# A change to a kernel

A Trainium2 kernel in Tile. Each change is traced through the code before it is run; then its result is given, and at the end why.

## The inputs

From the reference program:

~~~python
D_MODEL = 1024
BATCH = 1
SEQ = 256
DEPTH = 2
N_META = 16
HEAD_DIM = 64
N_Q_HEADS = 8
N_KV_HEADS = 2
GROUP = N_Q_HEADS // N_KV_HEADS
ATTN_WIDTH = N_Q_HEADS * HEAD_DIM
KV_WIDTH = N_KV_HEADS * HEAD_DIM
WINDOW = 128
BLOCK = 128
CONV_CH = D_MODEL // 2
CONV_WIDTH = 31
N_BUCKETS = 32
MAX_DISTANCE = 128
D_FF = 2816
N_EXPERTS = 8
TOP_K = 2
D_EXPERT = 1408
N_DENSE = (DEPTH + 1) // 2
N_MOE = DEPTH // 2
ALPHA = (2 * DEPTH) ** 0.25
BETA = (8 * DEPTH) ** -0.25
LN_EPS = 1e-5
Q_END = ATTN_WIDTH
K_END = Q_END + KV_WIDTH
V_END = K_END + KV_WIDTH
GLU_END = V_END + 2 * CONV_CH
GA_END = GLU_END + D_MODEL
GC_END = GA_END + D_MODEL
IN_WIDTH = GC_END
GRID_W = 64
CTX_LEN = 256
N_MIXERS = 2
N_HEADS = 16
HEAD_DIM_2 = D_MODEL // N_HEADS
NA_KH = 8
NA_KW = 16
NA_QCB = NA_KW
NA_KCB = 2 * NA_KW
WA_KV_HEADS = 4
WA_GROUPS = N_HEADS // WA_KV_HEADS
WA_WINDOW = 128
WA_BLOCK = 128
FFN_RES = 0.5
ROPE_BASE = 10000.0
N_MOD = 9
ALPHA_2 = (2 * DEPTH) ** 0.25
NEG_INF = -1e30
def setup_inputs(seed=0):
    out = dict(first_inputs(seed))
    for name, value in second_inputs(seed + 1).items():
        if name != "x":
            out[name + "_2"] = value
    return out
def setup_inputs(seed=0):
    import zlib
    import numpy as np
    out = dict(_drawn_inputs(seed))
    spreads = {}
    factors = {'conv_b': 4.659,
     'conv_ln_g': 14.112,
     'conv_ln_b': 26.286,
     'sinks': 23.664,
     'ctx_2': 121.39,
     'b_mod_2': 7.934,
     'na_rpb_2': 64.0,
     'wa_sinks_2': 143.894,
     'rel_bias': 2.817,
     'c_ctx_2': 3.21}
    for name, (base, spread) in spreads.items():
        noise = np.random.default_rng([zlib.crc32(name.encode()), seed]).standard_normal(out[name].shape)
        drawn = base * np.exp(spread * noise) if base else spread * noise
        out[name] = __import__('jax').numpy.asarray(drawn.astype(out[name].dtype))
    for name, factor in factors.items():
        out[name] = (out[name] * factor).astype(out[name].dtype)
    return out
~~~

## The kernel

This version passes the check below. Parts that the changes do not touch are left out, as marked.

~~~python
import functools
import itertools
import math
from contextlib import ExitStack, contextmanager, nullcontext
import numpy as np
import concourse.bass as bass
import concourse.tile as tile
from concourse import mybir
from concourse._compat import with_exitstack
from concourse.masks import make_identity
F32 = mybir.dt.float32
F32R = mybir.dt.float32r
# ... lines 13 to 15 left out
OP = mybir.AluOpType
PSUM = bass.MemoryType.PSUM
AX = mybir.AxisListType.X
P = 128
D = 1024
KD = D // P
SEQ = 256
N_META = 16
L = N_META + SEQ
CTX = 256
W2 = SEQ + CTX
LAT, CT = N_META, L
# ... lines 28 to 45 left out
PAR = [("emb_ln_g", D), ("emb_ln_b", D), ("ln1_g", 2 * D), ("ln1_b", 2 * D), ("ln2_g", 2 * D), ("ln2_b", 2 * D),
       ("conv_b", 2 * CONV_CH), ("conv_ln_g", 2 * CONV_CH), ("conv_ln_b", 2 * CONV_CH), ("c_2", D), ("c_ctx_2", D),
       ("ln_g_2", 6 * D), ("ln_b_2", 6 * D)]
# ... lines 49 to 110 left out
class Net:
    def __init__(self, ctx, tc, a):
        self.tc, self.nc, self.a = tc, tc.nc, a
        self.cp = ctx.enter_context(tc.tile_pool(name="const", bufs=1))
        self.raws = ctx.enter_context(tc.tile_pool(name="raws", bufs=1))
# ... lines 116 to 118 left out
    xtb = 3
# ... lines 120 to 123 left out
    def pool(self, name, **kw):
        return self.tc.tile_pool(name=name, bufs=1, reuse_waits="tile", **kw)
    @contextmanager
    def weights(self, parts):
        with ExitStack() as es:
            if parts > 2:
                wx = es.enter_context(self.pool("wx"))
                self.turns = itertools.cycle([(self.wp, 2), (wx, parts - 2)] + [(self.wp, 2)] * (parts == 3))
            else:
                self.turns = itertools.cycle([(self.wp, 2)])
            yield
    def unit(self, src, kc, ncol):
        nc = self.nc
        raw = self.raws.tile([P, kc, ncol], F32, name="raw", tag="raw", bufs=4)
        nc.sync.dma_start(out=raw, in_=src)
        wp, bufs = next(self.turns)
        w = wp.tile([P, 2, kc, ncol], F32R, name="wt", tag="wt", bufs=bufs)
        nc.scalar.activation(w[:, 0], raw, AF.Copy)
        nc.vector.tensor_sub(w[:, 1], raw, w[:, 0])
        return w[:, 0], w[:, 1]
    def wslice(self, w, k0, kc, c0, n):
        return w[k0 * P:(k0 + kc) * P, c0:c0 + n].rearrange("(k p) n -> p k n", p=P)
    def mm_ps(self):
        return self.pm.tile([P, 512], F32, name="mm", tag="mm", bufs=self.nmm)
    def tr_ps(self):
        return self.ps.tile([P, 512], F32, name="tr", tag="tr", bufs=2)
    def x_ps(self, tag, bufs=1):
        return self.px.tile([P, 512], F32, name=tag, tag=tag, bufs=bufs)
    def back_ps(self):
        return self.x_ps(*next(self.backs)) if self.backs else self.tr_ps()
# ... lines 154 to 160 left out
    def main_banks(self, n):
        self.nmm = n
        with self.pool(f"mm{n}", space=PSUM) as self.pm:
            yield
    @contextmanager
    def banks(self, name):
        with self.pool(name, space=PSUM) as self.px:
            yield
# ... lines 169 to 174 left out
        pt = self.mm_ps()
# ... lines 176 to 180 left out
    def linear(self, w, col0, ncols, u, c0, n, evac, kc=KD, step=256):
        for c in range(0, ncols, step):
            nn = min(step, ncols - c)
            wt = self.unit(self.wslice(w, 0, kc, col0 + c, nn), kc, nn)
            for m in range(nn // P):
                evac(c // P + m, self.prod(wt, m, u, c0, n, kc))
            self.fill()
    def split(self, src, hi, lo, scale=1.0):
        nc = self.nc
        nc.scalar.activation(hi, src, AF.Copy, scale=scale)
        if scale == 1.0:
            nc.vector.tensor_sub(lo, src, hi)
        else:
            nc.vector.scalar_tensor_tensor(lo, src, scale, hi, op0=OP.mult, op1=OP.subtract)
    def stats(self, src, n, f):
        st = self.ln.tile([P, 2, 6], F32, name="st", tag="st", bufs=4)
# ... lines 197 to 199 left out
    def moments(self, st, n, f):
        nc = self.nc
        mv = self.ln.tile([P, 3], F32, name="mv", tag="mv", bufs=4)
        nc.vector.bn_aggr(out=mv[:n, 0:2], in_=st[:n, :f // 512].rearrange("p a b -> p (a b)"))
        nc.vector.tensor_scalar(mv[:n, 1:2], mv[:n, 1:2], EPS, None, op0=OP.add)
        nc.gpsimd.tensor_tensor(mv[:n, 2:3], mv[:n, 1:2], self.mhalf[:n], op=OP.pow)
        return mv
    def center(self, xt, mv, n, f):
        nc = self.nc
        nc.vector.tensor_scalar(xt[:n, :f], xt[:n, :f], mv[:n, 0:1], mv[:n, 2:3],
                                op0=OP.subtract, op1=OP.mult)
    def to_tokens(self, r, cols, n, kc):
        nc = self.nc
        xt = self.ln.tile([P, kc * P], F32, name="xt", tag="xt", bufs=self.xtb)
        pts = []
        for h in range(kc // 4):
            pt = self.tr_ps()
            for k in range(4):
                nc.tensor.transpose(pt[:n, k * P:(k + 1) * P], r[:, 4 * h + k, cols:cols + n], self.ident)
            nc.scalar.activation(xt[:n, h * 512:(h + 1) * 512], pt[:n], AF.Copy)
            pts.append(pt)
        st = self.stats(lambda i: pts[i][:n], n, kc * P)
        self.center(xt, self.moments(st, n, kc * P), n, kc * P)
        return xt
    def to_features(self, xs, toks, kc, evac, later=None):
# ... lines 225 to 227 left out
        for k in range(kc):
# ... lines 229 to 231 left out
            for (t0, n), xt in zip(toks, xs):
                self.nc.tensor.transpose(pt[:, o + t0 - b0:o + t0 - b0 + n], xt[:n, k * P:(k + 1) * P],
# ... lines 234 to 245 left out
    def affine_out(self, g, b, ga, ba, u, ra, c0, n):
        nc = self.nc
        sl = slice(c0, c0 + n)
        def evac(k, pt):
            t = self.ln.tile([P, 272], F32, name="ut", tag="ut", bufs=2)[:, :n]
# ... lines 251 to 253 left out
        def later(k, pt):
            if k % 3 == 2:
                nc.vector.tensor_scalar(ra[:, k, sl], pt, ga[:, k:k + 1], ba[:, k:k + 1], op0=OP.mult, op1=OP.add)
# ... lines 257 to 259 left out
    def consts(self):
        self.ident = self.cp.tile([P, P], F32, name="ident")
        make_identity(self.nc, self.ident)
        self.mhalf = self.cp.tile([P, 1], F32, name="mhalf")
        self.nc.vector.memset(self.mhalf, -0.5)
    def params(self):
        nc, cp, a = self.nc, self.cp, self.a
# ... lines 267 to 270 left out
        self.cols = cp.tile([P, n], F32, name="cols")
        self.colsA = cp.tile([P, n], F32, name="colsA")
        nc.sync.dma_start(out=self.cols, in_=a["par"])
        self.sk1 = cp.tile([P, 2, NH1], F32, name="sk1")
        nc.scalar.dma_start(out=self.sk1.rearrange("p a b -> p (a b)"),
                            in_=bass.AP(tensor=a["sinks"].tensor, offset=a["sinks"].offset, ap=[[0, P], [1, 16]]))
        self.sk2 = cp.tile([P, NH2], F32, name="sk2")
        nc.scalar.dma_start(out=self.sk2,
                            in_=bass.AP(tensor=a["wa_sinks_2"].tensor, offset=a["wa_sinks_2"].offset, ap=[[0, P], [1, 16]]))
    def scaled_params(self, pool):
        nc, a = self.nc, self.a
        hc = self.cp.tile([P, 2, 2, KC], F32, name="hc")
        self.half = hc
        for i in range(2):
            for j, nm in enumerate(("conv_ln_g", "conv_ln_b")):
                nc.vector.tensor_scalar(hc[:, i, j], self.col(nm, 4 * i, 4), 0.5, None, op0=OP.mult)
        self.dw = pool.tile([P, 2, KC, CONV_W], F32, name="dw")
        dw = self.dw.rearrange("p i k j -> p (i k j)")
        nc.sync.dma_start(out=dw, in_=a["taps"])
        nc.vector.tensor_scalar(dw, dw, 0.5, None, op0=OP.mult)
    def col(self, name, i=0, n=KD, scaled=False):
        c = self.at[name] + i
        return (self.colsA if scaled else self.cols)[:, c:c + n]
    def silu_c(self):
        nc, cp, tc = self.nc, self.cp, self.tc
        s = cp.tile([P, KD, 32], F32, name="csilu")
        nc.vector.memset(s, 0.0)
        for t, nm in enumerate(("c_2", "c_ctx_2")):
            th = cp.tile([P, KD], F32, name=f"ct{t}")
            nc.scalar.activation(th, self.col(nm), AF.Tanh, scale=0.5)
            nc.vector.scalar_tensor_tensor(th, th, 1.0, self.col(nm), op0=OP.add, op1=OP.mult)
# ... lines 302 to 307 stand in the diff
        QW = 1536
        for qd in range(NMOD * D // QW):
            pt = self.wm_ps()
            for k in range(KD):
                raw = pool.tile([P, QW], F32, name="wm", tag="wm", bufs=self.nwm)
                nc.sync.dma_start(out=raw, in_=a["w_mod_2"][i, k * P:(k + 1) * P, qd * QW:(qd + 1) * QW])
                for j in range(4):
                    nc.tensor.matmul(pt[32 * j:32 * j + 32, :384], s[:, k, :], raw[:, j * 384:(j + 1) * 384],
                                     start=k == 0, stop=k == KD - 1, tile_position=(0, 32 * j))
                if k < KD - 1:
                    yield
            ev = pool.tile([P, 384], F32, name="wme", tag="wme", bufs=2)
            nc.scalar.activation(ev, pt[:, :384], AF.Copy)
            for t in range(2):
                with self.tc.issue_after(self.bias_read.ins) if qd + 6 * i < 4 else nullcontext():
# ... lines 323 to 328 stand in the diff
        rows = rows[:72, :3 * P].rearrange("r (t c) -> r t c", c=P)
        nc.gpsimd.dma_start(out=rows[:, 0:2], in_=md[i].rearrange("t (r c) -> r t c", c=P))
        nc.gpsimd.dma_start(out=rows[:, 2], in_=a["b_mod_2"][i].rearrange("(r c) -> r c", c=P))
        pt = self.tr_ps()
        for t in range(2):
            nc.vector.tensor_add(rows[:, t], rows[:, t], rows[:, 2])
            nc.tensor.transpose(pt[:, t * P:t * P + 72], rows[:, t], self.ident[:72, :72])
# ... lines 336 to 341 stand in the diff
                self.mods = None
    def mcol(self, i, t, j):
        return self.mod[:, i, t, j * KD:(j + 1) * KD]
    def modulated(self, i, t, js, g, b, nm):
        nc = self.nc
        G = self.cp.tile([P, KD], F32, name=f"G{nm}")
        B = self.cp.tile([P, KD], F32, name=f"B{nm}")
        sh, sc = self.mcol(i, t, js), self.mcol(i, t, js + 1)
        if g is None:
            nc.vector.tensor_scalar(G, sc, 1.0, None, op0=OP.add)
            return G, sh
        nc.vector.scalar_tensor_tensor(G, sc, 1.0, g, op0=OP.add, op1=OP.mult)
        nc.vector.scalar_tensor_tensor(B, sc, 1.0, b, op0=OP.add, op1=OP.mult)
        nc.vector.tensor_add(B, B, sh)
        return G, B
    def bias1_in(self, bp):
        nc, a = self.nc, self.a
        self.bias_in = []
        for nm, src, shape in (("oh", "onehot", [N_BUCKETS, WB]), ("rb", "rel_bias", [N_BUCKETS, NH1]),
                               ("mask1", "mask1", [P, 432])):
            t = bp.tile(shape, F32, name=nm)
            nc.scalar.dma_start(out=t, in_=a[src])
            self.bias_in.append(t)
    def bias1(self, pool, bp):
        nc, a, tc = self.nc, self.a, self.tc
        oh, rb, mask = self.bias_in
        B = pool.tile([P, NH1, 432], F32, name="bias1")
        pt = self.tr_ps()
# ... lines 370 to 383 left out
    def embed(self):
# ... lines 385 to 387 left out
        for i, (t0, n) in enumerate(TOK1):
            xt = self.ln.tile([P, D], F32, name="xt", tag="xt", bufs=self.xtb)
            nc.sync.dma_start(out=xt[:n], in_=a["meta_tokens"] if i == 0 else x[:, i - 1])
            xs.append(xt)
# ... lines 392 to 394 left out
        for (t0, n), xt in zip(TOK1, xs):
            mv = self.moments(self.stats(lambda i: xt[:n, i * 512:(i + 1) * 512], n, D), n, D)
            todo.append((xt, mv, n, D))
            if len(todo) > 1:
                self.center(*todo.pop(0))
        nc.vector.tensor_scalar(self.colsA, self.cols, ALPHA, None, op0=OP.mult)
        self.center(*todo.pop(0))
        return xs
    def attention1(self, i, pool, q, kT, vtok, B, o):
        nc = self.nc
        tiles = [(0, 16, 16, 0), (16, 128, 144, 16), (144, 128, 272, 160)]
        for q0, n, nk, b0 in tiles[i:]:
            for g in range(NKV1):
                S, m, rs = [], pool.tile([P, 4], F32, name="m1", tag="m1", bufs=2), \
                    pool.tile([P, 8], F32, name="rs1", tag="rs1", bufs=2)
                for hh in range(4):
# ... lines 411 to 414 left out
                    nc.tensor.matmul(sp[:n, :nk], q[po:po + HD, h // 2, q0:q0 + n], kT[po:po + HD, var, :nk],
                                     start=True, stop=True)
                    sb = pool.tile([P, L], F32, name="sb", tag="sb", bufs=6)
                    nc.vector.tensor_tensor_reduce(out=sb[:n, :nk], in0=sp[:n, :nk], in1=B[:n, h, b0:b0 + nk],
                                                   scale=1.0, scalar=self.sk1[:n, i, h:h + 1], op0=OP.add,
# ... lines 420 to 423 left out
                nc.vector.tensor_scalar(m[:n], m[:n], -1.0, None, op0=OP.mult)
# ... lines 425 to 430 left out
                pm = self.tr_ps()
                nch = (nk - 16) // P
                pts = []
                for hh in range(4):
                    nc.vector.tensor_scalar(S[hh][:n, :nk], S[hh][:n, :nk], rs[:n, 4 + hh:5 + hh], None, op0=OP.mult)
# ... lines 436 to 438 left out
                if nch:
                    for hh in range(4):
                        pb = self.tr_ps()
# ... lines 442 to 445 left out
                        nc.scalar.activation(PTb[:, :nch].rearrange("p a b -> p (a b)"), pb[:, :nch * P], AF.Copy)
                        pts.append(PTb)
                for hp in range(2):
# ... lines 449 to 457 left out
                    self.split(po_[:, :n], o[0][:, 2 * g + hp, q0:q0 + n], o[1][:, 2 * g + hp, q0:q0 + n])
                self.fill()
    def mixer1(self, i, pool, hA, u, B):
# ... lines 461 to 464 left out
        q, acc = hA[:, 0:4, CT:CT + L], hA[:, 4:8, CT:CT + L]
# ... lines 466 to 468 left out
        def kv_evac(m, pt):
            if m == 0:
                nc.scalar.activation(kT[:, 0], pt, AF.Copy)
                nc.vector.tensor_copy(kT[0:HD, 1], pt[HD:P])
                nc.vector.tensor_copy(kT[HD:P, 1], pt[0:HD])
            else:
                nc.scalar.activation(vT, pt, AF.Copy)
                tp = self.tr_ps()
# ... lines 477 to 482 left out
        for c in range(2):
            def val_evac(m, pt):
                nc.scalar.activation(hp[:, 2 * c + m, PAD:], pt, AF.Copy)
            def gate_evac(m, pt):
# ... lines 487 to 489 left out
                nc.vector.scalar_tensor_tensor(h, th, 1.0, h, op0=OP.add, op1=OP.mult)
# ... lines 491 to 493 left out
        def q_evac(m, pt):
            nc.scalar.activation(q[:, m, c0:c0 + n], pt, AF.Copy, scale=HD ** -0.5)
# ... lines 496 to 499 left out
        for s in range(2):
            def g_evac(m, pt):
                nc.scalar.activation(gt[s][:, m, c0:c0 + n], pt, AF.Tanh, scale=0.5)
            self.linear(w, 1792 + s * D, D, u, c0, n, g_evac)
        for k in range(KC):
            ac = acc[:, k, c0:c0 + n]
            nc.vector.tensor_scalar(ac, hp[:, k, c0:c0 + n], self.dw[:, i, k, 0:1], self.col("conv_b", 4 * i + k, 1),
                                    op0=OP.mult, op1=OP.add)
            for j in range(1, CONV_W):
                nc.vector.scalar_tensor_tensor(ac, hp[:, k, c0 + j:c0 + j + n], self.dw[:, i, k, j:j + 1], ac,
                                               op0=OP.mult, op1=OP.add)
        cT = [self.V[0][:, 4 * s:4 * s + 4, CT:CT + L] for s in range(2)]
        def conv_evac(k, pt):
# ... lines 513 to 515 left out
            nc.vector.tensor_scalar(y, pt, self.col("conv_ln_g", 4 * i + k, 1), self.col("conv_ln_b", 4 * i + k, 1),
                                    op0=OP.mult, op1=OP.add)
            nc.vector.scalar_tensor_tensor(y, th, 1.0, y, op0=OP.add, op1=OP.mult)
            self.split(y, cT[0][:, k, c0:c0 + n], cT[1][:, k, c0:c0 + n], scale=0.5)
        self.norm(acc, c0, toks, conv_evac, kc=KC)
        mix = self.V
        def pa_evac(m, pt):
            g = gt[0][:, m, c0:c0 + n]
            nc.vector.scalar_tensor_tensor(g, g, 1.0, pt, op0=OP.add, op1=OP.mult)
        def pc_evac(m, pt):
            ga, g = gt[0][:, m, c0:c0 + n], gt[1][:, m, c0:c0 + n]
            nc.vector.scalar_tensor_tensor(g, g, 1.0, pt, op0=OP.add, op1=OP.mult)
            nc.vector.tensor_add(g, g, ga)
            self.split(g, mix[0][:, m, c0:c0 + n], mix[1][:, m, c0:c0 + n], scale=0.5)
        self.linear(a["w_attn_proj"][i], 0, D, o, c0, n, pa_evac, kc=4, step=512)
        self.linear(a["w_conv_proj"][i], 0, D, cT, c0, n, pc_evac, kc=4, step=512)
# ... lines 532 to 534 left out
        self.linear(a["w_out"][i], 0, D, mix, c0, n, r_evac)
    def swiglu(self, pool, wa, ca, wv, cv, wd, u, c0, n, out_evac, parts=PARTS, scale_by=None, hbufs=10):
        nc = self.nc
        for pi, (f0, fn) in enumerate(parts):
            hid = []
            for c in range(0, fn, 2):
                m2 = min(2, fn - c)
                ua = self.unit(self.wslice(wa, 0, KD, ca + (f0 + c) * P, m2 * P), KD, m2 * P)
                uv = self.unit(self.wslice(wv, 0, KD, cv + (f0 + c) * P, m2 * P), KD, m2 * P)
# ... lines 544 to 555 left out
                self.fill(1 + (c == 2))
            for c in range(0, D, 256):
                wt = self.unit(self.wslice(wd, f0, fn, c, 256), fn, 256)
# ... lines 559 to 564 left out
                self.fill()
# ... lines 566 to 570 left out
    def route(self, pool, rp, h32):
# ... lines 572 to 589 left out
        pt = self.mm_ps()
# ... lines 591 to 594 left out
        pt = self.mm_ps()
# ... lines 596 to 606 left out
        pt = self.tr_ps()
# ... lines 608 to 610 left out
        pc = self.tr_ps()
# ... lines 612 to 614 left out
        nc.vector.tensor_scalar(pos[:, :, :NE], msk, -1.0e4, 1.0e4, op0=OP.mult, op1=OP.add)
# ... lines 616 to 618 left out
        nc.vector.tensor_scalar(g[:, :, 2:3], g[:, :, 1:2], 1.0, None, op0=OP.add)
        nc.vector.reciprocal(g[:, :, 2:3], g[:, :, 2:3])
        nc.vector.tensor_mul(g[:, :, 3:4], g[:, :, 1:2], g[:, :, 2:3])
        for t in range(2):
            for s in range(2):
                nc.vector.tensor_scalar(tw[:, t, s], tw[:, t, s], g[:, t, 2 + s:3 + s], None, op0=OP.mult)
# ... lines 625 to 633 left out
        nc.vector.tensor_reduce(rank, big, axis=AX, op=OP.add)
        for j in range(3):
            nc.vector.scalar_tensor_tensor(sel[:, j], rank, float(j), ov, op0=OP.is_equal, op1=OP.mult)
        for x in (pos, wgt):
# ... lines 638 to 640 left out
            nc.vector.tensor_reduce(x[:, :, NE:], pr, axis=AX, op=OP.add)
# ... lines 642 to 644 left out
        nc.vector.tensor_reduce(ix, sel, axis=AX, op=OP.add)
# ... lines 646 to 648 left out
    def moe(self, pool, xs, h32, hA):
        nc = self.nc
        rows = []
        for j, nm in enumerate(("ln1_g", "ln1_b")):
            ap = self.a[nm]
            rows.append(pool.tile([P, D], F32, name=f"r{nm}", tag=f"y{j}", bufs=2))
            nc.gpsimd.dma_start(out=rows[j], in_=bass.AP(tensor=ap.tensor, offset=ap.offset + D, ap=[[0, P], [1, D]]))
        with self.pool("route") as rp:
            pos, wgt, over = self.route(pool, rp, h32)
        xh = pool.tile([P, 2, D], F32R, name="xh")
        xl = pool.tile([P, 2, D], F32R, name="xl")
        for t in range(2):
            nc.vector.tensor_mul(xs[t], xs[t], rows[0])
            nc.vector.tensor_add(xs[t], xs[t], rows[1])
            self.split(xs[t], xh[:, t], xl[:, t])
        self.identr = pool.tile([P, P], F32R, name="identr")
        nc.vector.tensor_copy(self.identr, self.ident)
        args = (pool, pos, wgt, xh, xl)
        es = [nc.values_load(over[0:1, j:j + 1], engines=[mybir.EngineType.SP], min_val=0, max_val=NE - 1)
              for j in range(3)]
        n = nc.values_load(over[0:1, 3:4], min_val=0, max_val=3)
        runs = [[(e, 0), (e + 1, 0)] for e in range(0, NE, 2)] + [[(NE, P), (NE + 1, P)]]
        cur, late = self.dispatch(*args, runs[0]), None
        for j in range(NE // 2):
            ys = [self.expert(pool, 2 * j, cur, 0, late)]
            nxt = self.dispatch(*args, runs[j + 1]) if j < 3 else None
            ys.append(self.expert(pool, 2 * j + 1, cur, 1, None))
            late = functools.partial(self.combine, hA, ys, cur)
            cur = nxt
            if j == 1:
                self.na_bias(pool)
            if j == 2:
                self.enter_ctx(hA)
        cur = self.dispatch(*args, runs[-1])
        late()
        with self.tc.If(n > 1):
            ys = [self.expert(pool, es[j], cur, j, None) for j in range(2)]
            self.combine(hA, ys, cur)
        with self.tc.If(n == 1):
            self.combine(hA, [self.expert(pool, es[0], cur, 0, None)], cur)
        with self.tc.If(n > 2):
            cur = self.dispatch(*args, [(NE + 2, P)])
            self.combine(hA, [self.expert(pool, es[2], cur, 0, None)], cur)
    def dispatch(self, pool, pos, wgt, xh, xl, todo):
        nc = self.nc
        perm = pool.tile([P, 2, 2, P], F32R, name="perm", tag="perm", bufs=2)
        permT = pool.tile([P, 2, SEQ], F32R, name="permT", tag="permT", bufs=2)
        ws = pool.tile([P, 2], F32, name="ws", tag="ws", bufs=2)
        for i in range(2):
            e, s0 = todo[min(i, len(todo) - 1)]
            for t in range(2):
                nc.vector.tensor_scalar(perm[:, t, i], self.slots[:, s0 // P], pos[:, t, e:e + 1], None,
                                        op0=OP.is_equal)
        c0 = CT if todo[0][0] in (0, 4) else LAT
        u = [x[:, :, c0:c0 + 2 * P] for x in self.V]
        for k in range(0, KD, 2):
            for i, x in enumerate((xh, xl)):
                pt = self.x_ps("ga", 2)
                for j in range(2):
# ... lines 708 to 713 left out
                else:
                    nc.scalar.activation(dst, src, AF.Copy)
# ... lines 716 to 721 left out
        for i in range(len(todo)):
# ... lines 723 to 725 left out
            nc.scalar.activation(permT[:, i], pt.bitcast(F32), AF.Copy)
        return u, permT, ws
    def expert(self, pool, e, cur, s, late):
# ... lines 729 to 732 left out
        for c in range(0, D_EXP, 512):
# ... lines 734 to 742 left out
            pt = self.tr_ps()
# ... lines 744 to 747 left out
        y = [pool.tile([P, D], F32R, name=f"y{i}", tag=f"y{i}", bufs=2) for i in range(2)]
        for c in range(0, D, 512):
            pt = self.x_ps("pg", 1) if c else self.x_ps("pu", 1)
            self.by_slots(a["moe_w_down"], e, hT[0], hT[1], D_EXP // P, c, 512, pt)
            nc.scalar.activation(y[0][:, c:c + 512], pt, AF.Copy, scale=ws[:, s:s + 1])
            nc.vector.scalar_tensor_tensor(y[1][:, c:c + 512], pt, ws[:, s:s + 1], y[0][:, c:c + 512],
                                           op0=OP.mult, op1=OP.subtract)
# ... lines 755 to 766 left out
    def by_slots(self, w, e, uh, ul, kc, c, cn, pt):
        nc = self.nc
        for k0 in range(0, kc, 4):
            kn = min(4, kc - k0)
            src = w[0, bass.ds(e, 1), k0 * P:(k0 + kn) * P, c:c + cn].rearrange("e (k p) n -> p (e k) n", p=P)
            hi, lo = self.unit(src, kn, cn)
            for k in range(kn):
                first, last = k0 + k == 0, k0 + k == kc - 1
                nc.tensor.matmul(pt[:, :cn], uh[:, k0 + k], hi[:, k], start=first, stop=False)
                nc.tensor.matmul(pt[:, :cn], ul[:, k0 + k], hi[:, k], start=False, stop=False)
                nc.tensor.matmul(pt[:, :cn], uh[:, k0 + k], lo[:, k], start=False, stop=last)
    def ffn2(self, i, j, hA, n, after, order=(0, 1)):
# ... lines 779 to 782 left out
        for t in range(len(gs)):
            g = self.cp.tile([P, KD], F32, name=f"fg{i}{j}{t}")
            nc.vector.tensor_scalar(g, self.mcol(i, t, 2 + 6 * j), FFN_RES, None, op0=OP.mult)
            gates.append(g)
        def evac(m, pt, g):
            for t, (c0, cn) in enumerate(gs):
                if g[0] <= c0 < g[0] + g[1]:
                    r = hA[:, m, c0:c0 + cn]
                    nc.vector.scalar_tensor_tensor(r, pt[:, c0 - g[0]:c0 - g[0] + cn], gates[t][:, m:m + 1], r,
                                                   op0=OP.mult, op1=OP.add)
        def up(hid, ua, uv, g):
            sl = slice(g[0], g[0] + g[1])
            for m in range(2):
                pa = self.prod(ua, m, self.U, *g, KD)
                pv = self.prod(uv, m, self.U, *g, KD)
                t = pool.tile([P, n], F32, name="sl", tag="sl", bufs=2)[:, :g[1]]
                nc.scalar.activation(t, pa, AF.Silu)
                nc.vector.tensor_mul(t, t, pv)
                self.split(t, hid[m][0][:, sl], hid[m][1][:, sl])
        def down(hid, wt, c, g):
            for m in range(wt[0].shape[-1] // P):
                pt = self.mm_ps()[:, :g[1]]
                for k, (hh, hl) in enumerate(hid):
                    self.mm3(pt, wt[0][:, k, m * P:(m + 1) * P], wt[1][:, k, m * P:(m + 1) * P],
                             hh[:, g[0]:g[0] + g[1]], hl[:, g[0]:g[0] + g[1]], k == 0, k == len(hid) - 1)
                evac(c // P + m, pt, g)
        with self.pool("ffn") as pool:
            for pi, (f0, fn) in enumerate(PARTS2):
                hid = [[pool.tile([P, n], F32R, name=nm, tag=nm, bufs=8) for nm in ("hh", "hl")] for _ in range(fn)]
                todo = []
                for c in range(0, fn, 2):
                    ua = self.unit(self.wslice(w, 0, KD, (f0 + c) * P, 256), KD, 256)
                    uv = self.unit(self.wslice(w, 0, KD, D_FF + (f0 + c) * P, 256), KD, 256)
                    todo.append((c, ua, uv))
                    if pi == c == 0 and len(gs) == 2:
                        continue
                    for g in ([gs[x] for x in order] if len(todo) == 2 else [(0, n)]):
# ... lines 820 to 830 stand in the diff
                        after(gi)
    def ln2(self, i, j, hA, nxt):
        g, b = self.col("ln_g_2", (3 * i + j) * KD), self.col("ln_b_2", (3 * i + j) * KD)
        ga, ba = (self.col(nm, (3 * i + j) * KD, scaled=True) for nm in ("ln_g_2", "ln_b_2"))
        def f(t):
            G, B = self.modulated(nxt[0], t, nxt[1], g, b, f"{i}{j}{t}")
            c0 = t * SEQ
            self.norm(hA, c0, TOK2, self.affine_out(G, B, ga, ba, self.U, hA, c0, SEQ))
        return f
    def stack_q(self, dst, src, scale=1.0):
        nc = self.nc
        nc.scalar.activation(dst[0:HD], src, AF.Copy, scale=scale)
        nc.vector.scalar_tensor_tensor(dst[HD:P], src, scale, dst[0:HD], op0=OP.mult, op1=OP.subtract)
    def stack_k(self, kh, kl, src):
        nc = self.nc
        nc.scalar.activation(kh[0:HD], src, AF.Copy)
        nc.scalar.activation(kh[HD:P], src, AF.Copy)
        nc.vector.tensor_sub(kl[0:HD], src, kh[0:HD])
        nc.vector.tensor_copy(kl[HD:P], kl[0:HD].bitcast(F32))
    def scores(self, pool, it):
        nc = self.nc
        q, kh, kl, bias, init = it["q"], it["kh"], it["kl"], it["bias"], it["init"]
        nk = kh.shape[-1]
        sp = self.s_ps()
        nc.tensor.matmul(sp[:, :nk], q, kh, start=True, stop=False)
# ... lines 856 to 861 left out
        else:
# ... lines 863 to 865 left out
            nc.vector.tensor_tensor_reduce(out=sp[:, :nb], in0=sp[:, :nb], in1=bias, scale=1.0, scalar=init,
                                           op0=OP.add, op1=OP.min, accum_out=m)
# ... lines 868 to 873 left out
        self.norm_eng.tensor_scalar(Pt[:, :nk], Pt[:, :nk], rs, None, op0=OP.mult)
        return Pt
    def turn(self, it, Pt, i):
        nc = self.nc
        nch = it["kh"].shape[-1] // P
        tp = self.tr_ps()
# ... lines 880 to 885 left out
        else:
            nc.scalar.activation(dst, src, AF.Copy)
# ... lines 888 to 892 left out
    def attend(self, pool, items, fill):
        n = len(items)
        Pt = {}
        for i in range(n + 5):
# ... lines 897 to 912 left out
            if i < n - 1:
                fill(i)
    def mixer_out(self, i, w_o, hA, n, after):
        nc = self.nc
        def evac(m, pt, g):
            for t, (c0, cn) in enumerate(halves(n)):
                if g[0] <= c0 < g[0] + g[1]:
                    r = hA[:, m, c0:c0 + cn]
                    nc.vector.scalar_tensor_tensor(r, pt[:, c0 - g[0]:c0 - g[0] + cn], self.mcol(i, t, 5)[:, m:m + 1], r,
                                                   op0=OP.mult, op1=OP.add)
        wts = [(c, self.unit(self.wslice(w_o, 0, KD, c, 256), KD, 256)) for c in range(0, D, 256)]
# ... lines 924 to 940 left out
    def interleave(self, gens, length):
# ... lines 942 to 946 left out
        def fill(j, rest):
            if j < len(gens):
                n = -(-left[j] // rest)
                left[j] -= n
                for _ in itertools.islice(gens[j], n):
                    pass
        return need, fill
    def units(self, srcs):
        ahead = None
        for src, kc, ncol in srcs:
            w, ahead = ahead, self.unit(src, kc, ncol)
            if w is not None:
                yield w
        yield ahead
    def prod_steps(self, w, m, u, c0, n, evac):
        pt = self.mm_ps()[:, :n]
        for k in range(KD):
# ... lines 964 to 967 left out
            yield
    def token_steps(self, wt, u, t, out):
        nc = self.nc
        pt = self.mm_ps()[:, :256]
        for k in range(KD):
# ... lines 973 to 976 left out
            if k == KD - 1:
                nc.scalar.activation(out, pt, AF.Copy)
            if k % 2:
                yield
    def na(self, i):
# ... lines 982 to 984 left out
        with self.pool("na") as pool, self.tc.manual_schedule(engines={mybir.EngineType.PE}):
# ... lines 986 to 988 left out
            wu = self.units([(self.wslice(w, 0, KD, s * D + g4 * 256, 256), KD, 256)
                             for g4 in range(4) for s in range(3)])
            st = {}
            def products(g4):
# ... lines 993 to 998 left out
                for c0, cn in gs:
                    for m in range(2):
# ... lines 1001 to 1004 left out
                        yield from self.prod_steps(wq, m, self.U, c0, cn, q_evac)
                wk = next(wu)
                for c0, cn in gs:
                    for m in range(2):
# ... lines 1009 to 1013 left out
                        yield from self.prod_steps(wk, m, self.U, c0, cn, k_evac)
                wv = next(wu)
                for t in range(4):
                    yield from self.token_steps(wv, self.U, t, vt[:, t])
            need, fill = self.interleave([products(g4) for g4 in range(4)], 48)
# ... lines 1019 to 1029 left out
            def pair(p):
# ... lines 1031 to 1052 left out
                def done():
                    po = mine[-1]["po"]
                    if p < 6:
                        nc.scalar.activation(o32[:, p], po, AF.Copy)
# ... lines 1057 to 1066 left out
            self.attend(pool, items, lambda i: fill(i // 16 + 1, 16 - i % 16))
            for hq in range(6):
                self.split(o32[:, hq], self.U[0][:, hq], self.U[1][:, hq])
    def wa(self, i):
# ... lines 1071 to 1073 left out
        with self.pool("wa") as pool, self.tc.manual_schedule(engines={mybir.EngineType.PE}):
# ... lines 1075 to 1081 left out
            nc.vector.tensor_scalar(nsk, self.sk2, -1.0, None, op0=OP.mult)
# ... lines 1083 to 1085 left out
            def roped(pt, scale, put):
                x = pool.tile([P, SEQ], F32, name="rx", tag="rx", bufs=3)
                nc.scalar.activation(x, pt, AF.Copy, scale=scale)
                yield
                yield
                rp = self.tr_ps()
# ... lines 1092 to 1097 left out
            wu = self.units([(self.wslice(w, 0, KD, c, 256), KD, 256) for c in (DQ, DQ + DKV, 0, 256, 512, 768)])
            qs = {}
            def beside(steps, others):
                for _ in steps:
                    next(others, None)
                    yield
                for _ in others:
                    yield
            def products():
                wk = next(wu)
                side = iter(())
                for c0, cn in halves(W2):
                    for m in range(2):
# ... lines 1111 to 1115 left out
                        yield from beside(self.prod_steps(wk, m, self.U, c0, cn, put if c0 else got.append), side)
                        side = iter(()) if c0 else roped(got[0], 1.0, put)
                wv = next(wu)
                for t in range(4):
                    yield from self.token_steps(wv, self.U, t, vt[:, t])
            def queries(g4):
# ... lines 1122 to 1124 left out
                for m in range(2):
# ... lines 1126 to 1131 left out
                    yield from beside(self.prod_steps(wq, m, self.U, 0, SEQ, got.append), side)
                    side = roped(got[0], -HD ** -0.5, put)
                yield from side
            need, fill = self.interleave([products()] + [queries(g4) for g4 in range(4)], 18)
            items = []
            def pair(p):
# ... lines 1138 to 1149 left out
                def done():
                    po = mine[-1]["po"][:, :SEQ]
                    if p < 6:
                        nc.scalar.activation(o32[:, p], po, AF.Copy)
# ... lines 1154 to 1163 left out
            self.attend(pool, items, lambda i: fill(i // 8 + 2, 8 - i % 8))
            for hq in range(6):
                self.split(o32[:, hq], self.U[0][:, hq, 0:SEQ], self.U[1][:, hq, 0:SEQ])
    def final(self, hA, out):
        nc, a = self.nc, self.a
        off = (3 * 1 + 2) * D
        gb = []
        for nm in ("ln_g_2", "ln_b_2"):
            t = self.ln.tile([P, D], F32, name=f"row_{nm}")
            nc.scalar.dma_start(out=t, in_=bass.AP(tensor=a[nm].tensor, offset=a[nm].offset + off, ap=[[0, P], [1, D]]))
            gb.append(t)
        todo = []
        for t0, n in TOK2:
            pts = []
            for h in range(2):
                pt = self.back_ps() if t0 else self.tr_ps()
                for k in range(4):
                    nc.tensor.transpose(pt[:, k * P:(k + 1) * P], hA[:, 4 * h + k, t0:t0 + n], self.ident)
                pts.append(pt)
            todo.append((t0, pts, self.moments(self.stats(lambda i: pts[i], n, D), n, D)))
        for t0, pts, mv in todo:
            xt = self.ln.tile([P, D], F32, name="xt", tag="xt", bufs=self.xtb)
            for h in range(2):
                sl = slice(512 * h, 512 * h + 512)
                nc.vector.scalar_tensor_tensor(xt[:, sl], pts[h], mv[:, 0:1], gb[0][:, sl], op0=OP.subtract, op1=OP.mult)
                nc.vector.scalar_tensor_tensor(xt[:, sl], xt[:, sl], mv[:, 2:3], gb[1][:, sl], op0=OP.mult, op1=OP.add)
                nc.sync.dma_start(out=out[0, t0:t0 + P, sl], in_=xt[:, sl])
    def run(self, out):
        a = self.a
        self.consts()
        with ExitStack() as es:
            hA = self.block1(es)
            h2 = hA[:, :, LAT:LAT + W2]
            self.xtb = 3
            self.U = [x[:, :, LAT:LAT + W2] for x in self.V]
            with self.ffn_phase(4):
# ... lines 1200 to 1211 stand in the diff
                self.wa(1)
            with self.ffn_phase(4):
                self.mixer_out(1, a["wa_w_o_2"][0], h2, SEQ, self.ln2(1, 1, h2, (1, 6)))
                self.ffn2(1, 1, h2, SEQ, lambda t: None)
                self.final(h2, out)
    @contextmanager
    def ffn_phase(self, parts):
        with self.weights(parts), self.main_banks(3), self.banks("pf"), self.pool("ln2", side="right") as self.ln:
            self.lag, self.backs = 4, itertools.repeat(("tb", 3))
            yield
            self.lag, self.backs = 0, None
    def block1(self, es):
        nc, a = self.nc, self.a
        self.act = es.enter_context(self.pool("act", side="right"))
        hA = self.act.tile([P, KD, WID], F32, name="hA")
        u = self.V = [self.act.tile([P, KD, WID], F32R, name=f"u{s}") for s in range(2)]
        with ExitStack() as e1:
            e1.enter_context(self.main_banks(2))
            with ExitStack() as e2:
                e2.enter_context(self.banks("px1"))
                self.backs, self.lag = itertools.cycle([("sc", 2), ("sc", 2), ("pv", 1)]), 1
                bpool = e2.enter_context(self.pool("bias", side="right"))
                mp = e2.enter_context(self.pool("modw", side="right"))
                with self.weights(2):
                    with self.pool("ln") as self.ln:
                        with self.pool("bprep", side="right") as bp, self.tc.manual_schedule(engines=FIRST):
                            self.bias1_in(bp)
                            xs = self.embed()
                            self.to_features(xs, TOK1, KD, *self.affine_out(*self.ln_cols("emb_ln", 0), u, hA, 0, L))
# ... lines 1241 to 1249 stand in the diff
                    self.fill(4)
                    with self.pool("ffn1") as pool:
                        self.swiglu(pool, a["ffn_w_gate"][0], 0, a["ffn_w_up"][0], 0, a["ffn_w_down"][0],
                                    u, 0, L, self.add_evac(hA, 0, L))
                with self.weights(2):
                    with self.pool("ln") as self.ln:
                        self.norm(hA, 0, TOK1, self.affine_out(*self.ln_cols("ln2", 0), u, hA, 0, L))
                        self.mod_cols(self.ln, 0)
                    self.fill(4)
                    with self.pool("mix1") as pool, self.pool("lnc") as self.ln:
                        self.mixer1(1, pool, hA, u, B)
                self.fill(96)
            self.backs = itertools.cycle([("pg", 1), ("pu", 1), ("ga", 2), ("ga", 2)])
            g, b, ga, ba = self.ln_cols("ln1", 1)
            with self.weights(3), self.pool("moe") as pool, self.banks("pm"):
                h32 = hA[:, :, CT:CT + SEQ]
                def h_evac(k, pt):
                    nc.vector.tensor_scalar(h32[:, k], pt, g[:, k:k + 1], b[:, k:k + 1],
                                            op0=OP.mult, op1=OP.add)
                    nc.scalar.activation(hA[:, k, LAT:CT], pt, AF.Identity, scale=ga[:, k:k + 1],
                                         bias=ba[:, k:k + 1])
                self.xtb = 2
                with self.pool("ln", side="right") as self.ln:
                    xs = self.norm(hA, LAT, TOK2, h_evac)
                    self.backs, self.lag = None, 0
                    self.moe(pool, xs, h32, hA)
        return hA
    def enter_ctx(self, hA):
        nc = self.nc
        ctxp = self.a["ctx_2"].rearrange("b (t p) d -> p (b t) d", p=P)
        xs = []
        for t in range(2):
            xt = self.ln.tile([P, D], F32, name="xc", tag="xt", bufs=self.xtb)
            nc.sync.dma_start(out=xt, in_=ctxp[:, t])
            xs.append(xt)
        G, B = self.modulated(0, 1, 0, None, None, "in1")
        ev = self.affine_out(G, B, None, None, self.V, None, CT, CTX)
# ... lines 1287 to 1293 stand in the diff
def kernel_body(ctx: ExitStack, tc: tile.TileContext, a, out):
    Net(ctx, tc, a).run(out)
_INS = ["x", "meta_tokens", "rel_bias", "w_in",
        "sinks", "w_attn_proj", "w_conv_proj", "w_out", "ln1_g", "ln1_b", "ffn_w_gate", "ffn_w_up", "ffn_w_down",
        "router", "moe_w_gate", "moe_w_up", "moe_w_down", "ctx_2", "w_mod_2",
        "b_mod_2", "ln_g_2", "ln_b_2", "ffn_w_in_2", "ffn_w_out_2", "na_w_qkv_2", "na_w_o_2", "na_rpb_2",
        "wa_w_qkv_2", "wa_w_o_2", "wa_sinks_2"]
def kernel(**inputs):
    import concourse.bacc as _bacc
    from concourse.bass_utils import run_bass_kernel_spmd as _run
    nc = _bacc.Bacc("TRN2", target_bir_lowering=False, num_devices=1)
    arrays, args = {}, {}
    for name in _INS:
        arr = np.ascontiguousarray(inputs[name])
        arrays[f"in_{name}_dram"] = arr
        args[name] = nc.dram_tensor(f"in_{name}_dram", arr.shape, mybir.dt.from_np(arr.dtype),
                                    kind="ExternalInput").ap()
    laid = {"par": np.concatenate([np.reshape(inputs[n], (-1, P)) for n, _ in PAR]).T,
            "taps": np.reshape(inputs["conv_dw"], (2, CONV_W, KC, P)).transpose(3, 0, 2, 1).reshape(P, -1)}
    for name, arr in laid.items():
        arrays[f"in_{name}_dram"] = arr = np.ascontiguousarray(arr)
        args[name] = nc.dram_tensor(f"in_{name}_dram", arr.shape, mybir.dt.from_np(arr.dtype),
                                    kind="ExternalInput").ap()
    for name, arr in shape_constants().items():
        arrays[f"const_{name}_dram"] = arr
        args[name] = nc.dram_tensor(f"const_{name}_dram", arr.shape, mybir.dt.from_np(arr.dtype),
                                    kind="ExternalInput").ap()
    out = nc.dram_tensor("out_0_dram", (1, SEQ, D), F32, kind="ExternalOutput").ap()
# ... lines 1322 to 1325 left out
~~~

## The check

Each version is built for the chip and then run in the instruction-level simulator with its race detector on. The run must end, and the outputs must be finite and agree with the reference within bounds. A version can fail by a data race, a semaphore race, a deadlock, NaN or inf, wrong values, a read of memory that it has not written, or a refusal by the build. The simulator fills memory that was never written with NaN and refuses most reads of bytes that still belong to an earlier tile. Tile gives a tile its slot at its first write; tiles of one tag take their slots in the order in which the code first writes them, while other ready work may be reordered; a deadlock over slots is found when the kernel is built. The race detector takes semaphore waits and drains, with what follows from them, as order. Queue order serves between TensorE's matmuls and transposes, except in the row-tile case below; on another engine it does not order a compute instruction's write after an earlier compute instruction's read, whatever the distance. It also counts as data races, when nothing orders them, two engines on one PSUM bank and 32-partition quadrant, reads included; two matmuls from different row tiles of one tiling mode into one bank and quadrant; and two Pool instructions in which different Q7 cores both read or both write the same 16 partitions, the cores being counted from each operand's start partition. A wait on an engine's compute instruction covers its earlier compute instructions. Most reads of SBUF or PSUM bytes last written under another tensor's name are refused, padding included.

## Change 1, to the kernel above

~~~diff
--- before.py
+++ after.py
@@ -302,6 +302,10 @@
             nc.vector.tensor_scalar(s[:, :, t], th, 0.5, None, op0=OP.mult)
         self.mod = cp.tile([P, 2, 2, NMOD * KD], F32, name="mod")
         self.csilu = s
+        self.unit2 = cp.tile([P, 2, 32], F32, name="unit2")
+        nc.vector.memset(self.unit2, 0.0)
+        for t in range(2):
+            nc.vector.memset(self.unit2[:, t, t:t + 1], 1.0)
         self.md = tc.dram_tile([2, 2, NMOD * D], F32, name="md")
     def modulation(self, pool, i):
         nc, a, md, s = self.nc, self.a, self.md, self.csilu
@@ -323,6 +327,33 @@
                     nc.gpsimd.dma_start(out=md[i, t, qd * QW:(qd + 1) * QW].rearrange("(j n) -> j n", j=4),
                                         in_=ev[t:P:32])
             yield
+    def modulation_by_rows(self, i, q0, q1):
+        nc, a, md = self.nc, self.a, self.md
+        QW = 512
+        for qd in range(q0, q1):
+            acc = self.ln.tile([P, D], F32, name="macc", tag="xt", bufs=self.xtb).rearrange("p (t n) -> p t n", t=2)
+            for k0 in range(0, KD, 4):
+                raw = self.raws.tile([P, 4, QW], F32, name="raw", tag="raw", bufs=4)
+                nc.sync.dma_start(out=raw, in_=self.wslice(a["w_mod_2"][i], 4 * (k0 // 4), 4, qd * QW, QW))
+                for k in range(4):
+                    for t in range(2):
+                        c = self.csilu[:, k0 + k, t:t + 1]
+                        if k0 + k == 0:
+                            nc.vector.tensor_scalar(acc[:, t], raw[:, k], c, None, op0=OP.mult)
+                        else:
+                            nc.vector.scalar_tensor_tensor(acc[:, t], raw[:, k], c, acc[:, t], op0=OP.mult, op1=OP.add)
+                if k0 == 0:
+                    yield
+            pt = self.tr_ps()
+            for t in range(2):
+                for j in range(4):
+                    nc.tensor.matmul(pt[32 * j:32 * j + 32, :P], self.unit2[:, t], acc[:, t, j * P:(j + 1) * P],
+                                     start=t == 0, stop=t == 1, tile_position=(0, 32 * j))
+            ev = self.ln.tile([P, 272], F32, name="mev", tag="ut", bufs=2)[:, :P]
+            nc.scalar.activation(ev, pt[:, :P], AF.Copy)
+            for t in range(2):
+                nc.gpsimd.dma_start(out=md[i, t, qd * QW:(qd + 1) * QW].rearrange("(j n) -> j n", j=4), in_=ev[t:P:32])
+            yield
     def mod_cols(self, pool, i):
         nc, a, md = self.nc, self.a, self.md
         rows = pool.tile([P, D], F32, name="mrow", tag="xt", bufs=self.xtb)
@@ -336,6 +367,7 @@
         for t in range(2):
             nc.vector.tensor_copy(self.mod[:, i, t], pt[:, t * P:t * P + 72])
     mods = None
+    nfill = 0
     def fill(self, n=1):
         for _ in range(n):
             if self.mods is not None and next(self.mods, self) is self:
@@ -820,11 +852,15 @@
                         for c_, ua, uv in todo:
                             up(hid[c_:c_ + 2], ua, uv, g)
                     todo = []
+                    self.fill()
                 if pi < len(PARTS2) - 1 or len(gs) == 1:
                     for c in range(0, D, 256):
                         down(hid, self.unit(self.wslice(wd, f0, fn, c, 256), fn, 256), c, (0, n))
+                        self.fill()
                 else:
                     wts = [(c, self.unit(self.wslice(wd, f0, fn, c, 256), fn, 256)) for c in range(0, D, 256)]
+                    if i == 0 and j == 1:
+                        self.mod_cols(self.ln, 1)
                     for gi, g in enumerate(gs):
                         for c, wt in wts:
                             down(hid, wt, c, g)
@@ -1200,12 +1236,14 @@
                 g, b, ga, ba = self.ln_cols("ln2", 1)
                 G, B = self.modulated(0, 0, 0, g, b, "in0")
                 self.norm(h2, 0, TOK2, self.affine_out(G, B, ga, ba, self.U, h2, 0, SEQ))
+                self.mods = self.modulation_by_rows(1, 0, 9)
                 self.ffn2(0, 0, h2, W2, self.ln2(0, 0, h2, (0, 3)), order=(1, 0))
             self.nsc, self.npv, self.norm_eng = 3, 1, self.nc.vector
             with self.weights(2), self.main_banks(2), self.banks("pn"):
                 self.na(0)
             with self.ffn_phase(4):
                 self.mixer_out(0, a["na_w_o_2"][0], h2, W2, self.ln2(0, 1, h2, (0, 6)))
+                self.mods = self.modulation_by_rows(1, 9, 18)
                 self.ffn2(0, 1, h2, W2, self.ln2(0, 2, h2, (1, 0)))
                 self.ffn2(1, 0, h2, W2, self.ln2(1, 0, h2, (1, 3)))
             with self.weights(2), self.main_banks(2), self.banks("pw"):
@@ -1241,9 +1279,9 @@
                             self.scaled_params(bpool)
                             self.silu_c()
                             B = self.bias1(bpool, bp)
-                        self.mods = itertools.chain(self.modulation(mp, 0), self.modulation(mp, 1))
                     with self.pool("mix1") as pool, self.pool("lnc") as self.ln:
                         self.mixer1(0, pool, hA, u, B)
+                self.mods = self.modulation(mp, 0)
                 with self.weights(3):
                     with self.pool("ln") as self.ln:
                         self.norm(hA, 0, TOK1, self.affine_out(*self.ln_cols("ln1", 0), u, hA, 0, L))
@@ -1287,7 +1325,6 @@
         def later(k, pt):
             nc.scalar.activation(hA[:, k, CT:CT + CTX], pt, AF.Copy, scale=ALPHA)
         self.to_features(xs, TOK2, KD, ev, later)
-        self.mod_cols(self.ln, 1)
     def ln_cols(self, nm, i):
         return [self.col(f"{nm}_{x}", i * KD, scaled=sc) for sc in (False, True) for x in ("g", "b")]
 @with_exitstack
~~~

### Trace

1. The diff, hunk by hunk.
 - `silu_c`: adds const tile `unit2` [P,2,32] F32 (256 B per partition), zeroed, with column t of plane t set to 1.0.
 - New generator `modulation_by_rows(i,q0,q1)`: tags "xt", "raw" and "ut", one `tr_ps` bank, and writes to DRAM `md[i]` in 512-column pieces.
 - `nfill = 0`: unused in the printed lines.
 - `ffn2`: a `self.fill()` after each processed up step and after each non-final down slice; `self.mod_cols(self.ln, 1)` in the final part when i==0, j==1.
 - `run`: generators for pieces 0..8 before `ffn2(0,0)` and 9..17 before `ffn2(0,1)`.
 - `block1`: `self.mods` loses `modulation(mp, 1)`, and is set after `mixer1(0)` instead of before it.
 - `enter_ctx`: loses `self.mod_cols(self.ln, 1)`.

2. `unit2`. The memset of 0.0 and both memsets of 1.0 are on VectorE into one named tile, and Tile orders the overlapping writes. As lhsT, `self.unit2[:, t]` is [128,32] with ones in column t. Output row 32j+t is therefore the sum over partitions of `acc[:, t]`, and the other 31 rows receive zero. Both operands are F32 in SBUF and the output is PSUM. Legal.

3. PSUM flags in the new generator. The t=0 matmuls use start=True at quadrants 0, 1, 2, 3, columns 0..127. By the Trainium skill's PSUM page, a first matmul clears bits on the bank for the quadrants it writes, so j=1 leaves quadrant 0 alone. The t=1 matmuls find their bits set and add. All use row position 0, so no two row tiles share the bank. `(0, 32*j)` agrees with the output's start partition 32j. Closed.

4. Arithmetic and indices. k0=0 gives `wslice(...,0,4,...)` and k0=4 gives `wslice(...,4,4,...)`. `raw[:, k]` holds rows (k0+k)*128+p, matching `csilu[:, k0+k, t]`. The first product writes acc with `tensor_scalar`; the seven others accumulate. Piece 17 covers columns 8704..9215 and NMOD*D=9216, so the last one fits. `ev[t:P:32]` is 4 rows by 128 columns, matching "(j n) -> j n" with n=128. `raw` is 4*512 floats = 8 KiB, the size of an existing [8,256] unit. Correct.

5. Does a suspended generator hold an "xt" slot while `norm` wants them? It yields twice per piece: after k0==0 with acc live, and at the end. Nine pieces need 18 `next` calls. The PARTS2 values are left out; D_FF is 22 tiles, and `bufs=8` on `hh`/`hl` fits parts 8, 8, 6. Then up fills are 3+4+3=10 (c=0 of the first part is skipped by `continue`), and down fills are 4+4=8, in total 18. The generator reaches its last yield before `wts` of the last part, so no acc is live at `after(gi)`. Closed, under that split.

6. The second half and `mod_cols(1)`. In `ffn2(0,1)` 18 more fills complete pieces 9..17 before `self.mod_cols(self.ln, 1)`. Its result is first needed in `ln2(0,2,...,(1,0))`, through `modulated(1, ...)` inside `after(gi)`, which comes later in the code. `enter_ctx` itself uses `modulated(0, 1, 0, ...)`, which is i=0, so removing the call there leaves no early reader in it. Closed.

7. The moved generator for i=0. How many `next` calls does `modulation(mp, 0)` need? QW=1536 gives 6 pieces. Each yields for k=0..6 (7 times) and once after its stores, so 8 per piece and 48 in all. The stores of piece qd are written in the code only during `next` number 8*(qd+1): 8, 16, 24, 32, 40, 48.

8. How many calls happened before `self.mod_cols(self.ln, 0)` in the earlier version? mixer1(0) supplied, from `linear` and `attention1`: kv 1 (256 columns), GLU 4, q 2, gates 8, attention 3*2=6, `w_attn_proj` 2, `w_conv_proj` 2, `w_out` 4. That is about 29, though some of those calls are in left-out lines. After it come `self.fill(4)` and the swiglu fills.

9. Swiglu fills. Up steps give 11 (22 tiles in pairs) plus one extra per part longer than 2 from `self.fill(1 + (c == 2))`. Each part adds 4 down fills from `range(0, D, 256)`. The PARTS line is left out. For p parts longer than 2 tiles the count is 11+5p: 26 at three parts, 31 at four. With `self.fill(4)` that is 30 or 35. The earlier version thus had about 59 or 64, above 48.

10. The new version has only the 30 or 35, because `self.mods` is set after `self.mixer1(0, ...)`; during mixer1(0) `self.mods` is None and its fills do nothing. Between the new assignment and `mod_cols(self.ln, 0)` the printed calls are `norm`, `self.fill(4)`, `swiglu` and `norm`. Reaching 48 would need 44 swiglu fills, thus about seven parts of three tiles, against `hbufs=10`. No printed line drains the generator; the drain `self.fill(96)` stands after mixer1(1), later than the read. A fill inside the left-out lines of `norm` or `swiglu` cannot be excluded.

11. Trip by trip with 30 calls: pieces 0, 1, 2 are stored (calls 8, 16, 24), and piece 3 stops at k=5 with its bank open. `md[0, :, 0:4608]` is written and `md[0, :, 4608:9216]` is not. With 35 calls the unwritten part begins at 6144. `mod_cols` then issues `nc.gpsimd.dma_start(out=rows[:, 0:2], in_=md[i].rearrange(...))` over all 72 rows. Tile builds dependencies from earlier writes in the code, so stores emitted by later fills cannot feed this read; they are ordered behind it.

12. The consequence. Rows 36..71 of `rows` come from DRAM that nothing has written, which is NaN-filled. If the read went through, they would pass through `tensor_add` and the transpose into `self.mod[:, 0]`, and onward into the gates. The first wrong event is the DMA's read of unwritten `md`; NaN follows from it.

13. Weighing. The new row-sum matmuls and their slots close. The deciding fault is the lost mixer1(0) fills: 48 steps are needed and about 30 to 35 are supplied before the read of `md[0]`. It depends on code order, so it holds on every schedule. The remaining doubt is the left-out PARTS and hidden fills. The forecast is a read of memory never written, with NaN as the alternative name for the same fault.

Verdict before the run: it reads memory that it has not written, or goes out of bounds (chance of passing: 14 in 100).

### Result

The version produced NaN or inf.

~~~text
NonfiniteError: md_241 has 9216 nan elements, 50%
~~~

## Why change 1 failed

Another version passed the same check. Against the failing version:

~~~diff
--- before.py
+++ after.py
@@ -367,7 +367,6 @@
         for t in range(2):
             nc.vector.tensor_copy(self.mod[:, i, t], pt[:, t * P:t * P + 72])
     mods = None
-    nfill = 0
     def fill(self, n=1):
         for _ in range(n):
             if self.mods is not None and next(self.mods, self) is self:
@@ -709,6 +708,7 @@
             cur = nxt
             if j == 1:
                 self.na_bias(pool)
+                self.mod_cols(self.ln, 0)
             if j == 2:
                 self.enter_ctx(hA)
         cur = self.dispatch(*args, runs[-1])
@@ -1292,7 +1292,6 @@
                 with self.weights(2):
                     with self.pool("ln") as self.ln:
                         self.norm(hA, 0, TOK1, self.affine_out(*self.ln_cols("ln2", 0), u, hA, 0, L))
-                        self.mod_cols(self.ln, 0)
                     self.fill(4)
                     with self.pool("mix1") as pool, self.pool("lnc") as self.ln:
                         self.mixer1(1, pool, hA, u, B)
~~~

`mod_cols(self.ln, 0)` reads all of `md[0]`, but `modulation(mp, 0)` had stored only half of it. Each piece of 1536 columns takes 8 `next` calls, so the six pieces need 48. The change sets `self.mods` after `self.mixer1(0, ...)`, whose fills then do nothing. The printed calls left are `self.fill(4)` and about 26 in `swiglu`, 30 in all, so three pieces are stored and columns 4608 to 9215 are not. Over both t that is 2 * 4608 = 9216 elements, half of the 18432 in `md[0]`, exactly as the message says. The rule is in the code: a read depends only on writes emitted before it.

The earlier kernel had the same `mod_cols` line, protected by about 29 fills in `mixer1(0)`, some 59 before the read.

Removing the call after the `ln2` norm and placing it in `moe` at `j == 1` cures the fault. The read then follows `self.fill(96)`, by which the generator has finished, and precedes `enter_ctx`, the first printed use of `self.mod` for i=0. Dropping `nfill` is inert.

A chip would be harmed too (not run): the load would bring whatever DRAM held into half of the modulation, with later stores coming too late.

The trace in hindsight. Steps 7 to 11 decided it: 48 calls needed, 30 available, `md[0, :, 4608:9216]` unwritten. The message's 9216 elements and 50% match three stored pieces. Step 12 put the never-written read first with NaN following from it, and the message reports that NaN on `md` itself.

Steps 8 to 10 leaned on the left-out PARTS and on possible hidden fills. The result settles these: between 24 and 31 calls came before the read, so the 35-call branch of steps 9 and 11, ending at 6144, did not happen. The split 8, 8, 6 in step 5 was inferred; the passing version keeps those new lines, and its pass agrees with the closings of steps 5 and 6.

To carry over. When the start of a generator driven by `fill` is moved later, recount the calls between the new start and the first read of its results, against the calls it needs to finish.
